# A change to a kernel

A Trainium2 kernel in raw Bass. Each change is traced through the code before it is run; then its result is given, and at the end why.

## The inputs

From the reference program:

~~~python
D_MODEL = 1024
BATCH = 1
SEQ = 512
DEPTH = 1
CHUNK = 64
Q_BLOCK = 128
DA_HEADS = 4
DA_HEAD_DIM = 64
DA_WIDTH = DA_HEADS * 2 * DA_HEAD_DIM
SB_HEADS = 8
SB_HEAD_DIM = 64
SB_WIDTH = SB_HEADS * SB_HEAD_DIM
MIX_WIDTH = DA_WIDTH + SB_WIDTH
IN_WIDTH = 3 * DA_WIDTH + 3 * SB_WIDTH
REL_BUCKETS = 32
REL_MAX_DIST = 128
N_GROUPS = 4
EXPERTS_PER_GROUP = 8
N_EXPERTS = N_GROUPS * EXPERTS_PER_GROUP
TOP_K = 2
EXPERT_HIDDEN = 512
MOE_BLOCK = 256
EPS = 1e-6
CTX_LEN = 256
GRID_W = 64
FOURIER_GROUPS = 4
FOURIER_GROUP_DIM = 128
FOURIER_WIDTH = FOURIER_GROUPS * FOURIER_GROUP_DIM
MLA_HEADS = 8
QK_NOPE_DIM = 64
QK_ROPE_DIM = 32
V_HEAD_DIM = 64
Q_LORA_RANK = 256
KV_LORA_RANK = 128
MIX_WIDTH_2 = FOURIER_WIDTH + MLA_HEADS * V_HEAD_DIM
KV_COL = FOURIER_WIDTH + Q_LORA_RANK
IN_WIDTH_2 = FOURIER_WIDTH + Q_LORA_RANK + KV_LORA_RANK + QK_ROPE_DIM
D_FF = -(-8 * D_MODEL // (3 * 256)) * 256
ROPE_BASE = 10000.0
NORM_EPS = 1e-6
_drawn_inputs = setup_inputs
def setup_inputs(seed=0):
    out = dict(first_inputs(seed))
    for name, value in second_inputs(seed + 1).items():
        if name != "x":
            out[name + "_2"] = value
    return out
def setup_inputs(seed=0):
    import zlib
    import numpy as np
    out = dict(_drawn_inputs(seed))
    spreads = {}
    factors = {'qn_g': 2.677,
     'kn_g': 3.153,
     'lam_q1': 62.068,
     'sb_out_g': 2.824,
     'b_router_g': 53.608,
     'b_router_e': 6.544,
     'ctx_2': 3.155,
     'g_q_a_2': 8.0,
     'g_kv_a_2': 2.978,
     'lam_k2': 2.77,
     'subln_g': 4.071,
     'g_ffn': 2.86,
     'b_ada_2': 3.83,
     'g_post_mix_2': 4.877,
     'g_pre_ffn_2': 3.261,
     'g_post_ffn_2': 4.54}
    for name, (base, spread) in spreads.items():
        noise = np.random.default_rng([zlib.crc32(name.encode()), seed]).standard_normal(out[name].shape)
        drawn = base * np.exp(spread * noise) if base else spread * noise
        out[name] = __import__('jax').numpy.asarray(drawn.astype(out[name].dtype))
    for name, factor in factors.items():
        out[name] = (out[name] * factor).astype(out[name].dtype)
    return out
~~~

## The kernel

This version passes the check below. Parts that the changes do not touch are left out, as marked.

~~~python
from contextlib import ExitStack
import numpy as np
import concourse.bass as bass
from concourse import mybir
F32 = mybir.dt.float32
F32R = mybir.dt.float32r
SBUF_BYTES = 229376
I32 = mybir.dt.int32
ALU = mybir.AluOpType
ACT = mybir.ActivationFunctionType
AX = mybir.AxisListType.X
EPS = 1e-6
NSLOT = 5
SLOT = 4096
CAP = 64
NE = 32
NOVF = 15
NTILE = NE + NOVF
NCOL = NTILE + 1
NOBODY = 99999.0
NEG = -1e30
LN_EXP = 6
PROJ = (3, 4, 5, 2, 0, 1)
N_PARAM = 927
C_ID, C_BLK, C_ONE, C_NTRI, C_NONE, C_STRI, C_REV, C_IOTA, C_IE, C_THR, C_PERM, C_I99, C_THH, C_FOLD, C_TOK, C_END = (
    0, 128, 256, 384, 512, 640, 768, 896, 1024, 1056, 1064, 1192, 1200, 1208, 1272, 1276)
class Steps:
    def __init__(self, e, sem):
        self.e, self.sem, self.n = e, sem, 0
    def __call__(self, ins):
        self.n += 1
        ins.then_inc(self.sem, 1)
        self.e.wait_ge(self.sem, self.n)
def bc(a, n):
    return a.unsqueeze(len(a.shape)).to_broadcast(list(a.shape) + [n])
def mid(a, n):
    return a.unsqueeze(1).to_broadcast([a.shape[0], n, a.shape[1]])
def each(a):
    return a.unsqueeze(1).unsqueeze(1).to_broadcast([128, 2, 4, 32])
def mm(e, o, l, r, first, last):
    return e.matmul(o, l, r, start=first, stop=last, skip_group_check=True)
def acc(e, o, pairs):
    for k, (l, r) in enumerate(pairs):
        m = mm(e, o, l, r, k == 0, k == len(pairs) - 1)
    return m
def three(e, o, lh, ll, rh, rl, first, last):
    mm(e, o, lh, rh, first, False)
    mm(e, o, lh, rl, False, False)
    return mm(e, o, ll, rh, False, last)
def program(nc, I, out):
    ctx = ExitStack()
    with ctx:
        body(nc, ctx, I, out)
def body(nc, ctx, I, out):
    base, end = {}, [-(-(SBUF_BYTES - nc.sbuf_bytes_remaining) // 32) * 32]
    def sb(name, shape, dt=F32):
        base[name] = end[0]
        end[0] += -(-4 * int(np.prod(shape[1:])) // 32) * 32
        assert end[0] <= SBUF_BYTES
        return nc.alloc_sbuf_tensor_at(name, shape, dt, offset=base[name])
    def again(name, shape, on, at=0):
        return nc.alloc_sbuf_tensor_at(name, shape, F32R, offset=base[on] + 4 * at)
    def sem(name):
        return ctx.enter_context(nc.semaphore(name))
    ring = sb("ring", [128, NSLOT, SLOT])
    X = sb("X", [128, 4, 1024])
    B1 = sb("B1", [128, 4096])
    B23 = sb("B23", [128, 12288])
    B2, B3 = B23[:, 0:4096], B23[:, 4096:12288]
    TO = sb("TO", [128, 4096])
    TMP = sb("TMP", [128, 4096])
    CST = sb("CST", [128, C_END])
    PRM = sb("PRM", [128, N_PARAM + 320])
# ... lines 74 to 79 stand in the diff
    tdram = nc.dram_tensor("table", (CAP * NCOL, 2), F32, kind="Internal").ap()
    xndram = nc.dram_tensor("xnormed", (512, 1024), F32, kind="Internal").ap()
    bdram = nc.dram_tensor("biasrow", (4, 640), F32, kind="Internal").ap()
    ident = CST[:, C_ID:C_ID + 128]
    blk = CST[:, C_BLK:C_BLK + 128]
    ones = CST[:, C_ONE:C_ONE + 128]
    ntri = CST[:, C_NTRI:C_NTRI + 128]
    none = CST[:, C_NONE:C_NONE + 128]
    stri = CST[:, C_STRI:C_STRI + 128]
    rev = CST[:, C_REV:C_REV + 128]
    iota = CST[:, C_IOTA:C_IOTA + 128]
    iexp = CST[:, C_IE:C_IE + 32]
    thr, thh = CST[:, C_THR:C_THR + 7], CST[:, C_THH:C_THH + 7]
    i99 = CST[:, C_I99:C_I99 + 8]
    perm = CST[:, C_PERM:C_PERM + 128]
    tok = CST[:, C_TOK:C_TOK + 4]
    fold, fold_t = (CST[:, C_FOLD + 32 * k:C_FOLD + 32 * k + 32] for k in range(2))
    at = [0]
    def prm(n):
        at[0] += n
        assert at[0] <= N_PARAM + 320
        return PRM[:, at[0] - n:at[0]]
    g_attn, g_ffn, g_pre, g_pref, g_post, g_postf = (prm(8) for _ in range(6))
    qg, kg, sbg, slg, kvg = (prm(1) for _ in range(5))
    qag = prm(2)
    bada = prm(48)
    cc = prm(16).rearrange("p (k r) -> p k r", r=2)
    lam = prm(256)
    brt = prm(36)
    WR = prm(512).rearrange("p (c n) -> p c n", c=8)
    RB = prm(4)[0:32, :]
    assert at[0] == N_PARAM
    MOD = prm(96).rearrange("p (k r) -> p k r", r=2)
    Am = prm(16).rearrange("p (k r) -> p k r", r=2)
    Af = prm(8)
    GPm, GPf = prm(8), prm(8)
    ss, rs = prm(4), prm(4)
    sso, rso = prm(16), prm(16)
    nlam = prm(1)
    lt = prm(4)
    mx, nm, zz, rz = (prm(6) for _ in range(4))
    S = prm(8).rearrange("p (j t) -> p j t", j=2)
    small = prm(64)
    epsc = prm(1)
    incl = prm(32)
    xn = B1[:, :].rearrange("p (t n) -> p t n", t=4)
    junk, JX = TMP[:, 0:1024], TMP[:, 1024:2048]
    OHB = TMP[0:32, 3072:3712]
    brs = B3[0:4, 6144:6784]
    HH, HL = (again(n, [128, 8, 512], o) for n, o in (("HH", "B23"), ("HL", "TO")))
    dq, dk, sq, sk = (B3[:, 2048 * m:2048 * m + 2048].rearrange("p (m n) -> p m n", m=4) for m in range(4))
    dv = B1[:, 0:2048].rearrange("p (t n) -> p t n", t=4)
    sv = B1[:, 2048:4096].rearrange("p (t n) -> p t n", t=4)
    INIT = B1[0:64, 0:2 * NCOL].rearrange("p (n w) -> p n w", w=2)
    ADA_AT = {1: 0, 4: 1, 6: 2, 9: 3, 11: 4, 13: 5}
    SK_BANKS, DV_BANKS = (4, 5, 6, 3), (4, 5, 6, 3)
    UH, UL = ([again(f"{n}{k}", [128, 1024], "ring", SLOT * 3 + 2048 * k + a) for k in range(2)] for n, a in (("UH", 0), ("UL", 1024)))
    NORM = [ring[:, 0, 1280:1792], LW[:, 0:512]]
    TB = TO[:, 0:2048].rearrange("p (h n) -> p h n", h=4)
    SSQ = B2[:, 3584:4096]
    OD = TO[:, 2048:4096].rearrange("p (t n) -> p t n", t=4)
    CS = MISC[:, 0:256].rearrange("p (k r) -> p k r", r=32)
    lj, jk = MISC[:, 256:320], MISC[:, 320:448]
    ce = small[:, 0:16].rearrange("p (k r) -> p k r", r=2)
    AD = [TMP[:, 2048 + 512 * g:2560 + 512 * g] for g in range(2)] + [B2[:, 2048 + 512 * g:2560 + 512 * g] for g in range(2)]
    Z0 = small[:, 32:48]
    E = [[TMP[:, 1024 * k + 512 * j:1024 * k + 512 * j + 512] for j in range(2)] for k in range(3)]
    WT = [TMP[:, 3072 + 512 * k:3584 + 512 * k] for k in range(2)]
    DA = [(qt, h) for qt in (3, 2, 1, 0) for h in range(4)]
    oT = B3[:, 4096:6144].rearrange("p (m n) -> p m n", m=4)
    LP = [TMP[:, 1280 * k:1280 * k + 1280] for k in range(2)]
    AE = [TMP[:, 2560:3840], ring[:, 4, 2560:3840], ring[:, 0, 0:1280]]
    LH = [again(f"LH{k}", [128, 1280], "ring", SLOT * 4 + 1280 * k) for k in range(2)]
    LL = [again(f"LL{k}", [128, 1280], "TMP", 1280 * k) for k in range(2)]
    TRI = again("TRI", [128, 256], "TMP", 3840)
    ntr, nor = TRI[:, 0:128], TRI[:, 128:256]
    off = [0, 512, 896, 1152]
    grp = [(0, 512), (512, 896), (896, 1280)]
    split = [(0, 512), (512, 896), (896, 1152)]
    blocks = [[0], [1], [2, 3]]
    odv = TO[:, 2048:4096].rearrange("p (g n) -> p g n", n=128)
# ... lines 161 to 164 left out
    h2T = B3[:, 0:4096].rearrange("p (c n) -> p c n", c=8)
# ... lines 166 to 181 left out
    hcT = TO[:, 0:2048].rearrange("p (c n) -> p c n", c=8)
    crows = TO[:, 2048:4096].rearrange("p (t n) -> p t n", t=2)
# ... lines 184 to 201 left out
    WX = [B3[:, 0:4096], B2, ring[:, 3, :]]
# ... lines 203 to 215 left out
    DR = [B2[:, 128 * k:128 * k + 128] for k in range(4)]
    FT = B3[:, 0:1281]
    FCOS, FSIN = [FT[:, 257 * k:257 * k + 257] for k in range(2)], [FT[:, 514 + 255 * k:769 + 255 * k] for k in range(2)]
    FMID = FT[0:1, 1024:1281]
    CW, SW = B3[:, 2048:2560], B3[:, 2560:3072]
    Vv = B3[:, 4352:7424].rearrange("p (t n) -> p t n", t=6)
    KV = B3[:, 7424:7936]
    catT = B2.rearrange("p (c n) -> p c n", c=8)
    RC, RSn = TMP[:, 3072:3584], TMP[:, 3584:4096]
    qa = TO[:, 0:1024].rearrange("p (m n) -> p m n", m=2)
    QSQ, qden = [TMP[:, 0:512], TMP[:, 512:1024]], TMP[:, 0:512]
    QB = [ring[0:96, 3, 512 * h:512 * h + 512] for h in range(8)]
    KB = [ring[0:96, 4, 768 * h:768 * h + 768] for h in range(5)] + [TO[0:96, 1024 + 768 * h:1792 + 768 * h] for h in range(3)]
    KR = KB[0][64:96, :]
    KVc = ring[:, 4, 3840:4096]
    kraw_c, kraw = TO[:, 3328:3584], TO[:, 3584:4096]
    RT = LW[:, 0:512]
    KSQ, KDEN = TMP[:, 1024:1536], TMP[:, 1536:2048]
    xr, ur = TMP[:, 0:512], TMP[:, 512:1024]
    gpm = TO[:, 0:1024]
    gpf = TMP[:, 3072:4096]
    DG = [B2[:, 2048 + 512 * n:2560 + 512 * n] for n in range(4)]
    UT = [TMP[:, 0:512], TMP[:, 2048:2560]]
    UO = [TMP[:, 2560:2816], TMP[:, 2816:3072]]
    AG, FS = [TMP[:, 512:1024], TMP[:, 1024:1536]], TMP[:, 1536:2048]
    AM = [B3[0:1, 1408:1536], B3[0:1, 1536:1664]]
    PT = [B[:, 0:3072].rearrange("p (k n) -> p k n", k=6) for B in (B1, B3)]
    E2 = [TMP[:, 768 * k:768 * k + 768] for k in range(3)]
    sc = 96.0 ** -0.5
    yt = TMP[:, 1024:2048]
    XH, XL = (again(n, [128, 8, 512], "ring", SLOT * k) for n, k in (("XH", 3), ("XL", 4)))
    WH = [again(f"WH{k}", [128, 2048], o, 0) for k, o in enumerate(("B1", "TO"))]
    WL = [again(f"WL{k}", [128, 2048], o, 2048) for k, o in enumerate(("B1", "TO"))]
    xn3 = B3[:, 4096:8192].rearrange("p (t n) -> p t n", t=4)
    HF = [TMP[:, 2048 + 256 * k:2304 + 256 * k] for k in range(4)]
    aT = B23[:, 0:11264].rearrange("p (f n) -> p f n", f=22)
    SG = [TMP[:, 2048 + 512 * k:2560 + 512 * k] for k in range(2)]
    items, I_PROJ, I_ADA = [], [], {}
    for n in range(24):
        if n % 4 == 0:
            I_PROJ.append(len(items))
            items.append(I["w_in"][PROJ[n // 4]])
        if n in ADA_AT:
            I_ADA[ADA_AT[n]] = len(items)
            items.append(I["w_ada_2"][ADA_AT[n]])
    for b in range(6, 12):
        I_ADA[b] = len(items)
        items.append(I["w_ada_2"][b])
    ada_of = {i: b for b, i in I_ADA.items()}
    I_WO = len(items)
    items += [I["w_o"][h] for h in range(2)]
    I_EXP = len(items)
    use = []
    for x in range(NE):
        use += [(x, 0), (x, 1)]
        if 2 <= x < NE - 2 and x % 2 == 0:
            use += [(x - 2, 2), (x - 2, 3)]
    use += [(NE - 4, 2), (NE - 4, 3), (None, None), (NE - 2, 2), (NE - 2, 3)]
    item_of = {u: I_EXP + n for n, u in enumerate(use)}
    for x, part in use:
        if x is None:
            items.append(I["w_in_2"][:, 0:3328])
        elif part < 2:
            items.append(I["w13"][2 * x + part])
        else:
            items.append(I["w2"].rearrange("e p (h n) -> h e p n", h=2)[part - 2, x:x + 2].rearrange("r p n -> p r n"))
    i1 = item_of[None, None]
    iw, i0 = len(items), len(items) + 1
    items += [I["w_b_2"], I["w_in_2"][:, 3328:7424]]
    I_OUT = len(items)
    items += [I["w_out_2"][h] for h in range(2)]
    I_GU = len(items)
    items += [I["w_gu_2"][b] for b in range(11)]
    I_DN = len(items)
    items += [I["w_down_2"][:, 4096 * b:min(4096 * b + 4096, 22528)] for b in range(6)]
    turns = []
    for x in range(NE):
        turns += [(x, 0), (x, 1)]
        if 2 <= x < NE - 2 and x % 2 == 0:
# ... lines 295 to 303 stand in the diff
        if i < I_EXP:
# ... lines 305 to 311 stand in the diff
        if i == I_OUT:
            line_up = [where[i1], where[iw], where[i0]]
        k = LAST_SLOTS[i - i0 - 1] if i >= i0 + 1 - len(LAST_SLOTS) and i <= i0 else line_up[0]
        line_up.remove(k)
        line_up.append(k)
        if i in order:
            freed[k] = order[i]
        before.append(max([j for j in range(i) if where[j] == k], default=None))
        where.append(k)
        count[k] += 16
        landed.append(count[k])
# ... lines 323 to 329 stand in the diff
    W1, W0 = slot(i1, 8, 416), slot(i0, 8, 512)
    WQ = slot(iw, 2, 768)
    WKV = slot_at(iw, 1536, 2560)
# ... lines 333 to 339 stand in the diff
        sem(n) for n in ("prm_in", "cst_in", "ohb_in", "brow_out", "tbr_in", "zero_out"))
    x_sq, xs_act = sem("x_sq"), sem("xs_act")
    eps_set, zero_set, x_rstd, xn_act, xn_dve, qg_set, brow_mm, brow_cp = (
        sem(n) for n in ("eps_set", "zero_set", "x_rstd", "xn_act", "xn_dve", "qg_set", "brow_mm", "brow_cp"))
    xT_mm, hT_hi, hT_lo, proj_hi, proj_lo, proj_mm = (
        sem(n) for n in ("xT_mm", "hT_hi", "hT_lo", "proj_hi", "proj_lo", "proj_mm"))
    dn_act, dn_mm, dqk_out, dv_out, sq_out, sk_out, sv_out = (
        sem(n) for n in ("dn_act", "dn_mm", "dqk_out", "dv_out", "sq_out", "sk_out", "sv_out"))
    tb_set, lam_dot, lam_exp, lam_set, cs_exp, cs_set = (
        sem(n) for n in ("tb_set", "lam_dot", "lam_exp", "lam_set", "cs_exp", "cs_set"))
    da_r, da_q = sem("da_r"), sem("da_q")
    da_s, da_max, da_exp, da_w, da_T, da_wt, da_o, od_out = (
        sem(n) for n in ("da_s", "da_max", "da_exp", "da_w", "da_T", "da_wt", "da_o", "od_out"))
    ada_mm, ada_row, ada_T, ada_mod, mod_set = (sem(n) for n in ("ada_mm", "ada_row", "ada_T", "ada_mod", "mod_set"))
    tri_set, sb_z, sb_log, sb_relu, sb_lsel, sb_split, sb_s, sb_exp, sb_asel, sb_o, sb_oT = (
        sem(n) for n in ("tri_set", "sb_z", "sb_log", "sb_relu", "sb_lsel", "sb_split", "sb_s", "sb_exp", "sb_asel", "sb_o", "sb_oT"))
    sbn_act, sbn_mm, sbn_out, od_sq, od_rs, od_nrm, od_T, od_hi, od_lo, so_hi, so_lo = (
        sem(n) for n in ("sbn_act", "sbn_mm", "sbn_out", "od_sq", "od_rs", "od_nrm", "od_T", "od_hi", "od_lo", "so_hi", "so_lo"))
    wo_hi, wo_lo, wo_mm, x1 = (sem(n) for n in ("wo_hi", "wo_lo", "wo_mm", "x1"))
    h2_sq, h2_rs, h2_T, h2c_act, h2c_dve, h2n, lg_mm, lg_cp, lg_T, rt_step, ms_set, rank_mm, s0_set = (
        sem(n) for n in ("h2_sq", "h2_rs", "h2_T", "h2c_act", "h2c_dve", "h2n", "lg_mm", "lg_cp", "lg_T", "rt_step", "ms_set", "rank_mm", "s0_set"))
    eg_sub, e2_sub, eg_exp, gate_set, si_set = (sem(n) for n in ("eg_sub", "e2_sub", "eg_exp", "gate_set", "si_set"))
    oh_set, ga_mm, ga_xt, up_mm, up_sl, up_hg, hg_T, ht_cp, dn_mm2, yh_set, yl_set = (
        sem(n) for n in ("oh_set", "ga_mm", "ga_xt", "up_mm", "up_sl", "up_hg", "hg_T", "ht_cp", "down_mm", "yh_set", "yl_set"))
    tbl_out, tbl_in, idx_set, xn_out, xg_zero, row_set, cm_mm, cm_add = (
        sem(n) for n in ("tbl_out", "tbl_in", "idx_set", "xn_out", "xg_zero", "row_set", "cm_mm", "cm_add"))
    xg_in, pair_set = sem("xg_in"), sem("pair_set")
    up_half, dn_half, tail_mm, xo_sq = (sem(n) for n in ("up_half", "dn_half", "tail_mm", "xo_sq"))
    cleared = sem("cleared")
    ctx_in, cr_act, cr_dve, cT_mm, cT_dve = (sem(n) for n in ("ctx_in", "cr_act", "cr_dve", "cT_mm", "cT_dve"))
    cx_mm, cx_act, cx_dve = (sem(n) for n in ("cx_mm", "cx_act", "cx_dve"))
    go_dve, go_pe, go_act, ov_dve, ov_pe, ov_act, ov_wa, ov_wb, ov_w2, ov_step, ov_done = (
        sem(n) for n in ("go_dve", "go_pe", "go_act", "ov_dve", "ov_pe", "ov_act", "ov_wa", "ov_wb", "ov_w2", "ov_step", "ov_done"))
    spent = x_in + [prm_in, cst_in, ohb_in, brow_out, tbr_in, zero_out, eps_set, x_rstd, x_sq, xs_act, xn_act, xn_dve, qg_set, brow_mm, brow_cp,
                    xT_mm, hT_hi, hT_lo, proj_hi, proj_lo, proj_mm, dn_act, dn_mm, dqk_out, dv_out, sq_out, sk_out, sv_out,
                    tb_set, lam_dot, lam_exp, lam_set, cs_exp, cs_set, da_s, da_max, da_exp, da_w, da_q, da_r, da_T, da_wt, da_o, od_out,
                    ada_mm, ada_row, ada_T, ada_mod, tri_set, sb_z, sb_log, sb_relu, sb_lsel, sb_split, sb_s, sb_exp,
                    sb_asel, sb_oT, sbn_act, sbn_mm, sbn_out, od_sq, od_rs, od_nrm, od_T, od_hi, od_lo, so_hi, so_lo, wo_hi, x1,
                    sb_o, wo_lo, wo_mm, h2_sq, h2_rs, h2_T, h2c_act, h2c_dve, lg_mm, lg_cp, lg_T]
    again_ = iter(spent)
    ft_in, rope_in, out_done = (next(again_) for n in ("ft_in", "rope_in", "out_done"))
    xo_act, xo_T, hT_dve, hT_act = (next(again_) for n in ("xo_act", "xo_T", "hT_dve", "hT_act"))
    qa_mm, qa_act, qa_dve, qn_mm, kv_mm, kr_act, kvn_act, kvn_mm, kvn_dve = (
        next(again_) for n in ("qa_mm", "qa_act", "qa_dve", "qn_mm", "kv_mm", "kr_act", "kvn_act", "kvn_mm", "kvn_dve"))
    qr_mm, q_dve, q_act, kr_mm, kr_dve, pos_mm, pos_act, pos_dve, tu_mm, tu_dve = (
        next(again_) for n in ("qr_mm", "q_dve", "q_act", "kr_mm", "kr_dve", "pos_mm", "pos_act", "pos_dve", "tu_mm", "tu_dve"))
    v_mm, v_act, k_mm, k_dve, k_act, kr_pool = (next(again_) for n in ("v_mm", "v_act", "k_mm", "k_dve", "k_act", "kr_pool"))
    dg_set, sp_mm, sp_cp, cw_mm, cw_cp, fi_mm, fi_cp, eo_set, fc_mm, fc_cp, ft_mm, ft_cp, fo_cp = (
        next(again_) for n in ("dg_set", "sp_mm", "sp_cp", "cw_mm", "cw_cp", "fi_mm", "fi_cp", "eo_set", "fc_mm", "fc_cp", "ft_mm", "ft_cp", "fo_cp"))
    ml_s, ml_max, ml_e, ml_n, ml_T, ml_pt, ml_o, ml_cat = (
        next(again_) for n in ("ml_s", "ml_max", "ml_e", "ml_n", "ml_T", "ml_pt", "ml_o", "ml_cat"))
    wout_mm, gm_act, gm_dve, x3_act, x3n = (next(again_) for n in ("wout_mm", "gm_act", "gm_dve", "x3_act", "x3n"))
    h3_T, h3_act, h3_dve, h3_hi, h3_lo = (next(again_) for n in ("h3_T", "h3_act", "h3_dve", "h3_hi", "h3_lo"))
    gu_last, last_mm, gf_u = (sem(n) for n in ("gu_last", "last_mm", "gf_u"))
    ws_hi, ws_lo, gu_mm, sg_act, at_dve, as_hi, as_lo, down_mm, gf_act, gf_dve = (
        next(again_) for n in ("ws_hi", "ws_lo", "gu_mm", "sg_act", "at_dve", "as_hi", "as_lo", "ffn_down_mm", "gf_act", "gf_dve"))
    def consumed(j):
        if j in ada_of:
            return ada_mm, ada_of[j] + 1
        if j < I_WO:
            return proj_lo, 4 * I_PROJ.index(j) + 4
        if j < I_EXP:
            return wo_lo, 4 * (j - I_WO) + 4
        if j < I_OUT and j in (i1, iw, i0):
            return (kv_mm, 2) if j == i1 else (k_mm, 4) if j == iw else (fi_mm, 4)
        if j < I_OUT:
            x, part = use[j - I_EXP]
            return (up_half, up_mm, dn_half, dn_mm2)[part], x // 2 + 1 if part >= 2 else x + 1
        if j < I_GU:
            return wout_mm, 8
        if j < I_DN:
            return ws_lo, 2 * (j - I_GU) + 2
        return ws_lo, 22 + 2 * (j - I_DN) + 2
    def passes(step):
        def go(e):
            n = e.alloc_register("passes")
            e.reg_load(n, SMI[0:1, 8:9])
            with e.If_ne(n, 0):
                with e.Fori(0, e.snap(n, min_val=1, max_val=NOVF)):
                    step(e)
        return go
    def sp_pass(e):
        for s in (go_dve, go_pe, go_act):
            e.sem_inc(s, 1)
        e.wait_ge(ov_dve, 1)
        x = e.value_load(icell[:, 0:1], min_val=0, max_val=NE - 1)
        for h, w_in in enumerate((ov_wa, ov_wb)):
            e.dma_start(WX[h], I["w13"].rearrange("(e h) p n -> h e p n", h=2)[h, bass.ds(x, 1)].rearrange("e p n -> p (e n)")).then_inc(w_in, 16)
        e.dma_start(WX[2], I["w2"][bass.ds(x, 1)].rearrange("e p n -> p (e n)")).then_inc(ov_w2, 16)
        e.wait_ge(ov_dve, 6)
        for s in (ov_dve, ov_pe, ov_act, ov_wa, ov_wb, ov_w2):
            e.sem_clear(s)
    def sync(e):
        def load(i):
            n = items[i].shape[1:]
            to = slot_at(i, 0, n[0]) if len(n) == 1 else slot_at(i, 0, 4096).rearrange("p (r n) -> p r n", r=2)
            e.dma_start(to, items[i]).then_inc(slot_in[where[i]], 16)
        for t in range(4):
            e.dma_start(X[:, t, :], I["x"][0, 128 * t:128 * t + 128, :]).then_inc(x_in[t], 16)
        e.dma_start(slot_at(0, 0, 1024), items[0][:, 0:1024]).then_inc(unit0_in, 16)
        e.dma_start(PRM[:, 0:N_PARAM], I["PRM"]).then_inc(prm_in, 16)
        e.dma_start(slot_at(0, 1024, 4096), items[0][:, 1024:4096]).then_inc(slot_in[where[0]], 16)
        for i in range(1, 4):
            load(i)
        e.wait_ge(brow_cp, 2)
        e.dma_start(bdram, brs).then_inc(brow_out, 16)
        e.wait_ge(brow_out, 16)
        for i in range(4, I_ADA[8]):
            e.wait_ge(*consumed(before[i]))
            load(i)
        e.wait_ge(proj_mm, 24)
        for h in range(4):
            e.dma_start(TB[:, h, :], bass.AP(tensor=bdram.tensor, offset=640 * h, ap=[[1, 128], [1, 512]])).then_inc(tbr_in, 16)
        e.wait_ge(sb_o, 4)
# ... lines 454 to 474 stand in the diff
                    e.sem_clear(s)
                e.nop().then_inc(cleared, 1)
            if i == I_EXP + 72:
                e.wait_ge(*consumed(last_in_TO))
                e.dma_start(crows, I["ctx_2"][0].rearrange("(t p) n -> p t n", p=128)).then_inc(ctx_in, 16)
            e.wait_ge(*consumed(before[i]))
            load(i)
        e.wait_ge(dn_mm2, NE // 2 - 1)
        e.wait_ge(si_set, 1)
        passes(sp_pass)(e)
        e.nop().then_inc(ov_done, 1)
        e.dma_start(FT, I["FT"]).then_inc(ft_in, 16)
        e.wait_ge(tail_mm, 16)
        e.dma_start(TMP[:, 3072:4096], I["ROPE"]).then_inc(rope_in, 16)
        for i in range(I_OUT, len(items)):
            e.wait_ge(*consumed(before[i]))
            load(i)
        for k in range(4):
            for c, n in ((slice(0, 1024), 2),) if k < 3 else ((slice(0, 512), 1), (slice(512, 1024), 2)):
                e.wait_ge(gf_dve, 2 * k + n)
                e.dma_start(out[0, 128 * k:128 * k + 128, c], X[:, k, c]).then_inc(out_done, 16)
        e.wait_ge(out_done, 16 * 5)
    def gpsimd(e):
        e.wait_ge(xT_mm, 8)
        e.memset(INIT[:, :, 0], NOBODY).then_inc(zero_set, 1)
        e.memset(INIT[:, :, 1], 0.0).then_inc(zero_set, 1)
        def select(d):
            return e.affine_select(out=d, in_=d, compare_op=ALU.is_gt, fill=0.0, base=0, pattern=[[1, 128]], channel_multiplier=-1)
        for i in range(9):
            for g in (2, 1, 0):
                if i < 8:
                    e.wait_ge(sb_relu, 3 * i + 3 - g)
                    for c in blocks[g]:
                        select(LP[i % 2][:, off[c]:off[c] + 128]).then_inc(sb_lsel, 1)
                if i >= 1:
                    e.wait_ge(sb_exp, 3 * (i - 1) + 3 - g)
                    for c in blocks[g]:
                        select(AE[(i - 1) % 3][:, off[c]:off[c] + 128]).then_inc(sb_asel, 1)
        e.wait_ge(si_set, 1)
        e.wait_ge(gate_set, 2)
        for k in range(4):
            for j in range(2):
                e.indirect_dma_start(out=tdram, out_offset=bass.IndirectOffsetOnAxis(ap=SI[:, j, k:k + 1], axis=0),
                                     in_=SRC[:, k, j, :], in_offset=None).then_inc(tbl_out, 16)
        e.wait_ge(idx_set, 1)
        e.wait_ge(xn_out, 16)
        for p in range(2, NE // 2):
            e.wait_ge(ga_mm, 2 * p)
            e.memset(XG, 0.0).then_inc(xg_zero, 1)
            e.wait_ge(xg_zero, p - 1)
            e.indirect_dma_start(out=XG, out_offset=None, in_=xndram, in_offset=bass.IndirectOffsetOnAxis(ap=IDX[:, p:p + 1], axis=0),
                                 bounds_check=511, oob_is_err=False).then_inc(xg_in, 16)
        e.wait_ge(cleared, 1)
        e.wait_ge(kr_dve, 3)
        e.wait_ge(cx_dve, 3)
        e.wait_ge(qa_dve, 2)
        for h in range(1, 8):
            e.tensor_copy(KB[h][64:96, :], KR).then_inc(kr_pool, 1)
    def pe_pass(e):
        e.wait_ge(go_pe, 1)
        e.sem_clear(go_pe)
        e.wait_ge(ht_cp, NE)
        e.wait_ge(cm_add, 4 * NE - 8)
        e.wait_ge(ov_dve, 1)
        for c in range(8):
            m = acc(e, P[0][:, 64 * c:64 * c + 64], [(xn[:, i, 128 * c:128 * c + 128], OX[0][:, i, :]) for i in range(4)])
        m.then_inc(ov_pe, 1)
        for k in range(4):
            for d in range(2):
                m = mm(e, P[5][64 * d:64 * d + 64, 128 * k:128 * k + 128], OGX[:, k, :], ident, True, True)
        m.then_inc(ov_pe, 1)
        e.wait_ge(ov_dve, 2)
        e.wait_ge(ov_wa, 16)
        e.wait_ge(ov_wb, 16)
        for c in range(8):
            for j, r in enumerate((64, 0)):
                m = mm(e, P[2][r:r + 64, :], XX[:, c, :], WXU[c // 4][:, j, c % 4, :], c == 0, c == 7)
        m.then_inc(ov_pe, 1)
        e.wait_ge(ov_dve, 3)
        for f in range(4):
            m = e.transpose(P[4][:, 64 * f:64 * f + 64], HX[:, 128 * f:128 * f + 128], ident[0:64, 0:64])
        m.then_inc(ov_pe, 1)
        e.wait_ge(ov_dve, 4)
        e.wait_ge(ov_w2, 16)
        for f in range(4):
            for h in range(2):
                m = mm(e, P[6][64 * h:64 * h + 64, :], TX[:, f, :], WX2[:, h, f, :], f == 0, f == 3)
        m.then_inc(ov_pe, 1)
        e.wait_ge(ov_dve, 5)
        e.wait_ge(ov_act, 2)
        for k in range(4):
            for h in range(2):
                m = mm(e, P[2 * k + h], OGT[64 * h:64 * h + 64, 128 * k:128 * k + 128], YX[64 * h:64 * h + 64, :], True, True)
        m.then_inc(ov_pe, 1)
    def tensor(e):
# ... lines 570 to 579 left out
        def ada_product(b):
            w, o = slot(I_ADA[b], 8, 512), P[7 if b < 6 else 5]
# ... lines 582 to 586 left out
            e.wait_ge(slot_in[where[I_ADA[b]]], landed[I_ADA[b]])
# ... lines 588 to 596 left out
        for n in range(16):
            kind, u = n // 4, n % 4
            hi, lo = UH[n % 2][:, :], UL[n % 2][:, :]
            if kind < 2:
                hi, lo = (w.rearrange("p (c n) -> p c n", c=8) for w in (hi, lo))
# ... lines 602 to 606 left out
                for c in range(8):
# ... lines 608 to 611 left out
                    m = three(e, P[SK_BANKS[u] if kind else n], hi[:, c, :], lo[:, c, :], HH[:, c, :], HL[:, c, :], c == 0, c == 7)
# ... lines 613 to 618 left out
            else:
                hi, lo = (w.rearrange("p (c n) -> p c n", c=2) for w in (hi, lo))
# ... lines 621 to 625 left out
                for k in range(4):
# ... lines 627 to 632 left out
                    for c in range(2):
                        q = slice(128 * k, 128 * k + 128)
                        m = three(e, P[k if kind == 2 else DV_BANKS[k]], HH[:, 2 * u + c, q], HL[:, 2 * u + c, q], hi[:, c, :], lo[:, c, :],
# ... lines 636 to 639 left out
        def place(i, c):
            lo = 256 if c == 3 else 0
            return P[3 * (i % 2) + min(c, 2)][:, lo:lo + 512 - 128 * c]
# ... lines 643 to 648 left out
        def projection(j):
            n = 16 + j
            hi, lo = (w[n % 2][:, :].rearrange("p (c n) -> p c n", c=8) for w in (UH, UL))
# ... lines 652 to 654 left out
            for c in range(8):
                m = three(e, P[6], hi[:, c, :], lo[:, c, :], HH[:, c, :], HL[:, c, :], c == 0, c == 7)
# ... lines 657 to 720 left out
        def out_part(n, k):
            h, u = WO[n]
            hi, lo = (w[n % 2][:, :].rearrange("p (c n) -> p c n", c=2) for w in (UH, UL))
# ... lines 724 to 735 left out
            for c in range(2):
                q = slice(128 * k, 128 * k + 128)
                m = three(e, P[WO_BANKS[h][k]], rh[:, 2 * (u % 2) + c, q], rl[:, 2 * (u % 2) + c, q], hi[:, c, :], lo[:, c, :],
# ... lines 739 to 859 left out
        def down_pair(p, h):
            i = item_of[2 * p, 2 + h]
            w = slot_at(i, 0, 4096).rearrange("p (r f n) -> p r f n", r=2, f=4)
            e.wait_ge(slot_in[where[i]], landed[i])
# ... lines 864 to 896 left out
        for x in range(NE):
# ... lines 898 to 903 left out
            e.wait_ge(slot_in[where[i]], landed[i])
            for c in range(8):
# ... lines 906 to 909 left out
                if c == 4:
                    e.wait_ge(slot_in[where[j]], landed[j])
# ... lines 912 to 961 left out
        e.wait_ge(slot_in[where[i1]], landed[i1])
# ... lines 963 to 975 left out
        e.wait_ge(slot_in[where[iw]], landed[iw])
# ... lines 977 to 1071 left out
        e.wait_ge(slot_in[where[i0]], landed[i0])
# ... lines 1073 to 1114 left out
        for i in range(35):
# ... lines 1116 to 1140 left out
            if i in (32, 33):
                h = i - 32
                e.wait_ge(slot_in[where[I_OUT + h]], landed[I_OUT + h])
# ... lines 1144 to 1234 left out
    def scalar(e):
# ... lines 1236 to 1259 left out
        def proj_high(n):
            w, u = slot(I_PROJ[n // 4], 8, 512), n % 4
            src = w[:, 2 * u:2 * u + 2, :] if n // 4 in (2, 3) else w[:, :, 128 * u:128 * u + 128]
            if n < 4:
                src = slot(I_PROJ[0], 8, 128, 1024 * u)
            if n == 0:
                e.wait_ge(unit0_in, 16)
            elif u == 0 or n == 1:
                e.wait_ge(slot_in[where[I_PROJ[n // 4]]], landed[I_PROJ[n // 4]])
# ... lines 1269 to 1291 left out
        def logs(i, g):
            lo, hi = grp[g]
            d, n = LP[i % 2][:, lo:hi], 9 * i + 3 * (2 - g)
# ... lines 1295 to 1297 left out
            e.activation(d, P[3 * (i % 2) + g][:, 0:hi - lo], ACT.Abs).then_inc(sb_log, 1)
# ... lines 1299 to 1302 left out
        def exps(y, g):
            lo, hi = grp[g]
# ... lines 1305 to 1307 left out
            e.activation(AE[y % 3][:, lo:hi], P[3 * (y % 2) + g][:, 0:hi - lo], ACT.Exp).then_inc(sb_exp, 1)
# ... lines 1309 to 1334 left out
        def wo_high(n):
            h, u = WO[n]
            if n % 4 == 0:
                e.wait_ge(slot_in[where[I_WO + h]], landed[I_WO + h])
# ... lines 1339 to 1342 left out
            e.activation(UH[n % 2][:, :].rearrange("p (c n) -> p c n", c=2), slot(I_WO + h, 8, 512)[:, 2 * u:2 * u + 2, :],
# ... lines 1344 to 1434 left out
        for x in range(NE):
            if x == 24:
                ln_exp_table()
                e.wait_ge(ctx_in, 16)
                for k in range(2):
                    e.activation(TO[:, 0:1024], crows[:, k, :], ACT.Square, accum_out=sso[:, k:k + 1]).then_inc(cr_act, 1)
# ... lines 1441 to 1594 left out
        def ffn_high(n):
            if n < 22:
                i = I_GU + n // 2
                src = slot(i, 16, 128, 2048 * (n % 2))
            else:
                i = I_DN + (n - 22) // 2
                src = slot(i, 2, 1024, 2048 * (n % 2))
            if n % 2 == 0:
                e.wait_ge(slot_in[where[i]], landed[i])
# ... lines 1604 to 1705 left out
    def vector(e):
# ... lines 1707 to 1719 left out
        def proj_low(n):
            w, u = slot(I_PROJ[n // 4], 8, 512), n % 4
            src = w[:, 2 * u:2 * u + 2, :] if n // 4 in (2, 3) else w[:, :, 128 * u:128 * u + 128]
            if n < 4:
                src = slot(I_PROJ[0], 8, 128, 1024 * u)
            hi, lo = (x[n % 2][:, :].rearrange("p (c n) -> p c n", c=src.shape[1]) for x in (UH, UL))
            e.wait_ge(proj_hi, n + 1)
            minus(lo, src, hi).then_inc(proj_lo, 1)
# ... lines 1728 to 1781 left out
        for i in range(10):
            for g in (2, 1, 0):
                if i < 8:
                    k, (lo, hi), (a, b) = i % 2, grp[g], split[g]
                    d, n = LP[k][:, lo:hi], 3 * i + 2 - g
                    e.wait_ge(sb_log, 3 * n + 3)
                    e.scalar_tensor_tensor(out=d, in0=P[3 * k + g][:, 0:hi - lo], scalar=0.0, in1=d, op0=ALU.max,
# ... lines 1789 to 1824 left out
        def wo_low(n):
            h, u = WO[n]
            hi, lo = (x[n % 2][:, :].rearrange("p (c n) -> p c n", c=2) for x in (UH, UL))
            e.wait_ge(wo_hi, n + 1)
            minus(lo, slot(I_WO + h, 8, 512)[:, 2 * u:2 * u + 2, :], hi).then_inc(wo_lo, 1)
# ... lines 1830 to 2213 left out
        def ffn_low(n):
            if n < 22:
                src = slot(I_GU + n // 2, 16, 128, 2048 * (n % 2))
            else:
                src = slot(I_DN + (n - 22) // 2, 2, 1024, 2048 * (n % 2))
            hi, lo = (w[n % 2][:, :].rearrange("p (c n) -> p c n", c=src.shape[1]) for w in (WH, WL))
            e.wait_ge(ws_hi, n + 1)
            minus(lo, src, hi).then_inc(ws_lo, 1)
# ... lines 2222 to 2303 left out
    c[:, C_IE:C_IE + 32] = np.arange(32)[None, :]
    c[:, C_THR:C_THR + 7] = CAP * np.arange(1, 8)[None, :]
    c[:, C_THH:C_THH + 7] = CAP * np.arange(1, 8)[None, :] - 0.5
    c[:, C_I99:C_I99 + 8] = np.arange(8)[None, :] - 99
    for i in range(128):
        h = (i // 8) % 2
        c[i + 8 if h == 0 else i - 8, C_PERM + i] = -1 if h == 0 else 1
    c[:, C_TOK:C_TOK + 4] = p[:, None] + 128 * np.arange(4)[None, :]
    c[:, C_FOLD:C_FOLD + 32] = np.tile(np.eye(32), (4, 1))
    c[:, C_FOLD + 32:C_FOLD + 64] = np.tile(c[0:32, C_PERM:C_PERM + 32], (4, 1))
    rel = np.arange(640) - 511
    n = np.abs(rel)
    nf = np.maximum(n, 1).astype(f)
    large = 8 + (np.log(nf / f(8)) / f(np.log(16.0)) * f(8)).astype(np.int32)
    bucket = np.where(rel > 0, 16, 0) + np.where(n < 8, n, np.minimum(large, 15))
    ohb = (np.arange(32)[:, None] == bucket[None, :]).astype(f)
    ohb[:, :639] = ohb[:, 638::-1].copy()
    q = np.arange(512)
    a = 2 * np.pi * (np.outer(q[:257], q[:257]) % 512) / 512
    cos, sin = (np.cos(a) / 256).astype(f), (np.sin(a) / 256).astype(f)
    ft = np.zeros((128, 1281), f)
    for k in range(2):
        ft[:, 257 * k:257 * k + 257] = cos[128 * k:128 * k + 128]
        ft[:, 514 + 255 * k:769 + 255 * k] = sin[128 * k:128 * k + 128, 1:256]
    ft[0, 1024:1281] = cos[256]
    inv = f(10000.0) ** (-np.arange(8, dtype=f) / f(8))
    rope = np.zeros((32, 1024), f)
    for i in range(32):
        pos = (q // 64 if i < 16 else q % 64).astype(f)
        ang = pos * inv[i % 8]
        rope[i, 0:512], rope[i, 512:1024] = np.cos(ang), np.sin(ang)
    return {"CST": c, "OHB": ohb, "FT": ft, "ROPE": np.tile(rope, (4, 1))}
_INS = ["x", "ctx_2"]
def packed(a):
    def cols(v):
        return v.reshape(-1, 128).T
    def twice(v):
        return np.concatenate([v.reshape(-1), v.reshape(-1)])[:, None]
    def every(*vs):
        v = np.concatenate([v.reshape(-1) for v in vs])
        return np.broadcast_to(v[None, :], (128, v.size))
    rb = np.zeros((128, 4), a["rel_bias"].dtype)
    rb[0:32] = a["rel_bias"]
    wr = np.zeros((1024, 64), a["w_router_g"].dtype)
    wr[:, 0:4], wr[:, 4:36] = a["w_router_g"][0], a["w_router_e"][0]
    return np.ascontiguousarray(np.concatenate([
        cols(a["g_attn"]), cols(a["g_ffn"]), cols(a["g_pre_mix_2"]), cols(a["g_pre_ffn_2"]), cols(a["g_post_mix_2"]),
        cols(a["g_post_ffn_2"]), twice(a["qn_g"]), twice(a["kn_g"]), twice(a["sb_out_g"]), cols(a["subln_g"]),
        cols(a["g_kv_a_2"]), cols(a["g_q_a_2"]), cols(a["b_ada_2"]),
        np.stack([cols(a["c_2"]), cols(a["c_ctx_2"])], axis=2).reshape(128, 16),
        every(a["lam_q1"], a["lam_k1"], a["lam_q2"], a["lam_k2"]), every(a["b_router_g"], a["b_router_e"]),
        wr.reshape(8, 128, 64).transpose(1, 0, 2).reshape(128, 512), rb], axis=1))
def tiles(w, n):
    k, m = w.shape
    return np.ascontiguousarray(w.reshape(k // 128, 128, m // n, n).transpose(2, 1, 0, 3).reshape(m // n, 128, k // 128 * n))
def parted(w, n):
    h = w.reshape(w.shape[0], 8, -1)
    return np.concatenate([h[..., :n].reshape(w.shape[0], -1), h[..., n:].reshape(w.shape[0], -1)], axis=1)
def weights(a):
    gu = np.concatenate([tiles(a[n][0], 128)[:, :, None] for n in ("w_gate_2", "w_up_2")], axis=2)
    w_in_2, w_f = a["w_in_2"][0], a["w_fourier_2"][0]
    turn = 2 * np.pi * np.outer(np.arange(128), np.arange(128)) / 128
    f_c = np.concatenate([np.cos(turn), np.sin(turn)], axis=1).astype(w_f.dtype)
    w13 = np.stack([np.concatenate([tiles(w, 512) for w in a[n][0]]).reshape(NE, 128, 2, 2048) for n in ("w1", "w3")], axis=3)
    w13 = np.ascontiguousarray(w13.transpose(0, 2, 1, 3, 4).reshape(2 * NE, 128, 4096))
    w_in = tiles(a["w_in"][0], 512)
    w_in[PROJ[0]] = w_in[PROJ[0]].reshape(128, 8, 4, 128).transpose(0, 2, 1, 3).reshape(128, 4096)
    return {
        "w_in": w_in, "w_ada_2": tiles(a["w_ada_2"][0], 512), "w_o": tiles(a["w_o"][0], 512),
        "w13": w13,
        "w2": np.ascontiguousarray(np.concatenate([tiles(w, 1024) for w in a["w2"][0]])
                                   .reshape(NE, 128, 4, 2, 512).transpose(0, 1, 3, 2, 4)).reshape(NE, 128, 4096),
        "w_in_2": np.concatenate([tiles(w_in_2[:, 512:928], 416)[0], tiles(w_in_2[:, 0:512], 512)[0]], axis=1),
        "w_b_2": np.concatenate([tiles(parted(a["w_q_b_2"][0], 64), 768)[0], tiles(parted(a["w_kv_b_2"][0], 64), 1024)[0],
                                 w_f.transpose(1, 0, 2).reshape(128, 512), f_c], axis=1),
        "w_out_2": tiles(a["w_out_2"][0], 512),
        "w_gu_2": np.ascontiguousarray(gu.reshape(11, 2, 128, 2048).transpose(0, 2, 1, 3).reshape(11, 128, 4096)),
        "w_down_2": tiles(a["w_down_2"][0], 1024)[0],
    }
# ... lines 2383 to 2389 stand in the diff
    host = {n: np.asarray(a) for n, a in inputs.items()}
    given.update(weights(host))
    given["PRM"] = packed(host)
    for n, a in given.items():
        arrays[f"in_{n}"] = a
        I[n] = nc.dram_tensor(f"in_{n}", a.shape, mybir.dt.from_np(a.dtype), kind="ExternalInput").ap()
    out = nc.dram_tensor("out_0", (1, 512, 1024), F32, kind="ExternalOutput").ap()
    program(nc, I, out)
    r = _run(nc, [arrays], core_ids=[0])
    return r.results[0]["out_0"]
~~~

## The check

Each version is built for the chip and then run in the instruction-level simulator with its race detector on. The run must end, and the outputs must be finite and agree with the reference within bounds. A version can fail by a data race, a semaphore race, a deadlock, NaN or inf, wrong values, a read of memory that it has not written, or a refusal by the build. The simulator fills memory that was never written with NaN and refuses most reads of bytes that still belong to an earlier tile. The race detector takes semaphore waits and drains, with what follows from them, as order. Queue order serves between TensorE's matmuls and transposes, except in the row-tile case below; on another engine it does not order a compute instruction's write after an earlier compute instruction's read, whatever the distance. It also counts as data races, when nothing orders them, two engines on one PSUM bank and 32-partition quadrant, reads included; two matmuls from different row tiles of one tiling mode into one bank and quadrant; and two Pool instructions in which different Q7 cores both read or both write the same 16 partitions, the cores being counted from each operand's start partition. A wait on an engine's compute instruction covers its earlier compute instructions. Most reads of SBUF or PSUM bytes last written under another tensor's name are refused, padding included.

## Change 1, to the kernel above

~~~diff
--- before.py
+++ after.py
@@ -74,6 +74,7 @@
     LW = sb("LW", [128, 512])
     SMI = sb("SMI", [128, 28], I32)
     MISC = sb("MISC", [128, 448])
+    MORE = sb("MORE", [128, SLOT])
     ps = ctx.enter_context(nc.psum_tensor("ps", [128, 8, 512], F32))
     psf = ps[:, :, :].rearrange("p b n -> p (b n)")
     P = [ps[:, b, :] for b in range(8)]
@@ -295,9 +296,9 @@
             turns += [(x - 2, 2), (x - 2, 3)]
     turns += [(NE - 4, 2), (NE - 4, 3), (NE - 2, 2), (NE - 2, 3), (None, None)]
     order = {item_of[u]: n for n, u in enumerate(turns)}
-    FIRST_SLOTS, LAST_SLOTS, LEAVE_TO = [1, 2, 0, 4, NSLOT + 2, NSLOT + 1, 3, NSLOT], (1, 2), I_EXP + 61
+    FIRST_SLOTS, LAST_SLOTS, LEAVE_TO = [NSLOT + 3, 1, 2, 0, 4, NSLOT + 2, NSLOT + 1, 3, NSLOT], (1, 2), I_EXP + 61
     where, before, landed = [], [], []
-    line_up, count = [], [0] * (NSLOT + 3)
+    line_up, count = [], [0] * (NSLOT + 4)
     early = [0, 1, 2, 4, 1, 0, 4, 1, 2, 4, 1, 2, 1, 2, 0, 4, 1, 2, 0, 4]
     freed = {}
     for i in range(len(items)):
@@ -305,7 +306,7 @@
             line_up = [early[i]]
         if i == I_EXP:
             line_up = FIRST_SLOTS
-        if I_EXP + 8 <= i < iw:
+        if I_EXP + 9 <= i < iw:
             line_up.sort(key=freed.get)
         if i == LEAVE_TO:
             line_up.remove(NSLOT + 2)
@@ -323,7 +324,7 @@
     last_in_TO = max(j for j in range(len(items)) if where[j] == NSLOT + 2)
     def slot_at(i, lo, hi):
         k = where[i]
-        return ring[:, k, lo:hi] if k < NSLOT else (B3[:, 0:4096], B3[:, 4096:8192], TO)[k - NSLOT][:, lo:hi]
+        return ring[:, k, lo:hi] if k < NSLOT else (B3[:, 0:4096], B3[:, 4096:8192], TO, MORE)[k - NSLOT][:, lo:hi]
     def slot(i, n, cols, at=0):
         return slot_at(i, at, at + n * cols).rearrange("p (c n) -> p c n", c=n)
     ADA_DA = {i: 6 + i // 2 for i in range(0, 12, 2)}
@@ -333,7 +334,7 @@
     WF, FC = slot_at(iw, 2560, 3072), slot_at(iw, 3072, 3328)
     wv = WKV[:, 512:1024]
     WO2 = [slot(I_OUT + h, 8, 512) for h in range(2)]
-    slot_in = [sem(f"slot{k}_in") for k in range(NSLOT + 3)]
+    slot_in = [sem(f"slot{k}_in") for k in range(NSLOT + 4)]
     x_in = [sem(f"x{t}_in") for t in range(4)]
     unit0_in = sem("unit0_in")
     prm_in, cst_in, ohb_in, brow_out, tbr_in, zero_out = (
@@ -454,21 +455,22 @@
         e.wait_ge(dn_mm, 8)
         load(I_ADA[8])
         load(I_ADA[9])
-        for i in range(I_ADA[10], I_EXP + 2):
+        for i in range(I_ADA[10], I_EXP):
             e.wait_ge(*consumed(before[i]))
             load(i)
-        for i in range(I_EXP + 2, I_EXP + 4):
+        load(I_EXP)
+        for i in range(I_EXP + 1, I_EXP + 5):
             e.wait_ge(*consumed(before[i]))
             load(i)
         e.wait_ge(wo_mm, 32)
-        load(I_EXP + 4)
         load(I_EXP + 5)
         load(I_EXP + 6)
+        load(I_EXP + 7)
         e.wait_ge(lg_mm, 1)
-        load(I_EXP + 7)
+        load(I_EXP + 8)
         e.wait_ge(h2n, 4)
         e.dma_start(xndram.rearrange("(t p) n -> p t n", p=128), xn).then_inc(xn_out, 16)
-        for i in range(I_EXP + 8, i0 + 1):
+        for i in range(I_EXP + 9, i0 + 1):
             if i == I_EXP + 48:
                 e.wait_ge(up_mm, 12)
                 for s in spent:
@@ -2383,7 +2385,7 @@
 def kernel(**inputs):
     import concourse.bacc as _bacc
     from concourse.bass_utils import run_bass_kernel_spmd as _run
-    nc = _bacc.Bacc("TRN2", target_bir_lowering=False, num_devices=1)
+    nc = _bacc.Bacc("TRN2", target_bir_lowering=False, num_devices=1, dynamic_dma_scratch_size=2048)
     arrays, I = {}, {}
     given = {n: np.ascontiguousarray(inputs[n]) for n in _INS}
     given.update(constants())
~~~

### Trace

1. The hunks, in order.
 - A new tile `MORE` [128, 4096] in SBUF.
 - `FIRST_SLOTS` gets slot 8 (`NSLOT + 3`) in front, and `count` grows to 9.
 - The sort by `freed` starts at I_EXP+9.
 - `slot_at` maps slot 8 to `MORE`.
 - `slot_in` gains a ninth semaphore.
 - In `sync`, load(I_EXP) has no wait, I_EXP+1..I_EXP+4 wait on `consumed(before[i])`, I_EXP+5..7 follow `wo_mm` 32, and I_EXP+8 follows `lg_mm` 1. The main loop starts at I_EXP+9.
 - `Bacc` gets `dynamic_dma_scratch_size=2048`.

2. Space, in bytes per partition:
 - ring 81920, X 16384, B1 16384, B23 49152, TO 16384, TMP 16384: 196608.
 - CST 5120, PRM 4992, LW 2048, SMI 128, MISC 1792: 210688.
 - MORE 16384: 227072.
 With 2048 of scratch the total is 229120, against 229376. It fits with 256 bytes spare if the scratch is the only reservation. With 16384 of scratch the old total was 227072, so the old code fits too.

3. Is the smaller scratch too small for the Pool DMAs? Eight scatters of 128 rows, at about 8 rows plus one completion per engine, make roughly 72 descriptors per ring. 2048 bytes at 16 bytes each hold 128. The gathers are paced by `ga_mm`. The Trainium skill (DMA) says rings live in an SBUF carveout; no overflow shows from these counts.

4. Item numbers. Twenty-four projection steps give 6 `w_in` and 6 `w_ada_2` items, then 6 more ada items, so I_WO = 18 and I_EXP = 20. `early` ends with 16→slot 1, 17→slot 2, 18→slot 0, 19→slot 4.

5. First expert loads. u is the index in `use`. u=0→8 (MORE, `before` None), 1→1 (before 16), 2→2 (17), 3→0 (18), 4→4 (19), 5→7 (TO), 6→6 (B3 high), 7→3, 8→5 (B3 low). Is a load left without its wait? load(I_EXP) touches only fresh `MORE`. Items 1..4 wait on their predecessors. TO, B3 high and ring 3 follow `wo_mm` 32, and B3 low follows `lg_mm` 1. These are the same buffers behind the same waits as in the old order, so this closes.

6. Middle trips. `turns` equals `use` until the tail, so sorting by `freed` is a plain rotation of nine. At u=48 the explicit `up_mm` 12 still stands before the clears. At u=61 the sorted line is [3,5,8,1,2,0,4,7,6]. TO was last used at u=59, part (20,1). Removing 7 leaves [3,5,8,1,2,0,4,6]. The `crows` load at u=72 waits on `consumed(last_in_TO)`, which now names u=59. That closes.

7. Tail of `use`. x=28 takes u=82,83 with w2 of 26 at 84,85; x=29 takes 86,87; x=30 takes 88,89; x=31 takes 90,91; then (28,2)=92, (28,3)=93, i1=94, (30,2)=95, (30,3)=96, then iw and i0. With period 8 from u=61:
 - u=93 → position 0 → slot 3.
 - u=94 (i1) → position 1 → slot 5, which is `B3[:, 0:4096]`.
 - u=95 → slot 8, and u=96 → slot 1.
 The old rotation of seven, [6,3,5,1,2,0,4], gave i1 slot 0, (30,2) slot 4, and (30,3) slot 6.

8. Does i1 in B3 low meet another user? `WX = [B3[:, 0:4096], B2, ring[:, 3, :]]` is written in `sp_pass`. After the pass `e.dma_start(FT, I["FT"])` writes `B3[:, 0:1281]`. i1 is read as `W1 = slot(i1, 8, 416)`, columns 0:3328, and is released by `kv_mm` 2. Before these writes `sync` waits on `dn_mm2` 15, not on `kv_mm`. `turns` puts i1's use after the last down pair. So both writes would destroy W1, and the `FT` write is unordered with its reads. This is a fault if the program gets that far.

9. The waits of the last loads. `LAST_SLOTS` gives iw slot 1 and i0 slot 2. The last item in slot 1 is now u=96 = (30,3). `consumed` returns `dn_mm2`, x//2+1 = 16. Formerly slot 1's last was u=92 = (28,2), giving `dn_half` 15, and slot 2's last was u=93 = (28,3), giving `dn_mm2` 15. So `sync` must now see `dn_mm2` 16 before it loads iw, and it reaches `passes(sp_pass)` only after iw and i0.

10. Can `dn_mm2` reach 16 before the overflow pass? `sp_pass` supplies `go_pe`, `go_dve` and `go_act`. `pe_pass` begins with `e.wait_ge(go_pe, 1)`. Where `tensor` calls the passes relative to `down_pair(15, ...)` is in left-out lines. The printed evidence is:
 - `sync` asks only `dn_mm2` NE//2-1 = 15 before the pass.
 - `pe_pass` waits explicitly on `ht_cp` NE = 32, which a finished last down pair would already have needed.
 - It waits on `cm_add` 4*NE-8 = 120, all pairs but the last.
 - The old layout kept w2 of pair 15 in slots 4 and 6, clear of all three `WX` buffers.
 All of this fits a pass that runs before the last down pair.

11. With that placement PE stands at `go_pe` with `dn_mm2` at 15, while `sync` stands at `dn_mm2` 16 before iw and has not issued `go_pe`. Neither moves. The cycle needs at least one overflow tile in `SMI[0:1, 8:9]`, or a wait of PE on `ov_done`. The inputs scale `b_router_g` by 53.6; if that makes the groups strongly uneven, 1024 choices against 64 per expert make overflow very likely.

12. Does i0 add anything? Slot 2 was last used at u=89 = (30,1), released by `up_mm` 31. This is already met, so only iw blocks.

13. Weighing. The early slots, the space and the TO hand-over hold. Two faults sit at the tail: the iw load waits for the last down pair before the pass is started, and i1 lies in B3 low, where `WX[0]` and `FT` land. The first is met earlier, since `sync` stops before it issues either B3 write. If the hidden call order put the pass after the last pair, the B3 race would show instead. The forecast is a hang.

Verdict before the run: it deadlocks (chance of passing: 3 in 100).

### Result

The version deadlocked.

~~~text
DeadlockException: Deadlock detected!
simulate(): machine quiescent with 5 timeline(s) still parked — deadlock:
  Core 0: PE waits for SP, SP waits for PE.
  The program has branches, so an instruction said to be still to come may never run.
  Core 0: PE is stuck at I-7900 (EventSemaphore, just before kernel.py:41): ov_done (Sem252) is 0 and must be >= 1. SP I-476 (EventSemaphore, just before kernel.py:488) would add 1, but comes 29 instructions after I-423, where SP is stuck.
  Core 0: SP is stuck at I-423 (DMACopy, kernel.py:437): down_mm (Sem216) is 15 and must be >= 16. PE I-7942 (Matmult, kernel.py:41) would add 1, but comes 37 instructions after I-7900, where PE is stuck.
  Core 0: DVE is stuck at I-3771 (EventSemaphore, just before kernel.py:2100): ov_done (Sem252) is 0 and must be >= 1. SP I-476 (EventSemaphore, just before kernel.py:488) would add 1, but comes 29 instructions after I-423, where SP is stuck.
  Core 0: PL is stuck at I-762 (EventSemaphore, just before kernel.py:534): hT_hi (Sem131) is 0 and must be >= 3. DVE I-3857 (TensorTensor, kernel.py:2144) would add 1, but comes 59 instructions after I-3771, where DVE is stuck; 2 more instructions would add to it.
  Core 0: ACT is stuck at I-1615 (EventSemaphore, just before kernel.py:1492): ov_done (Sem252) is 0 and must be >= 1. SP I-476 (EventSemaphore, just before kernel.py:488) would add 1, but comes 29 instructions after I-423, where SP is stuck.
~~~

## Trying a fix

Steps 9 and 11 found it: SP I-423 is the `iw` load, whose slot 1 `before` is (30,3), so it needs `down_mm` 16, while PE stands at `ov_done`. The repair tried here places (30,3) elsewhere; step 8's `i1` in `B3[:, 0:4096]` needs mending too.

~~~diff
--- before.py
+++ after.py
@@ -297,5 +297,5 @@
     turns += [(NE - 4, 2), (NE - 4, 3), (NE - 2, 2), (NE - 2, 3), (None, None)]
     order = {item_of[u]: n for n, u in enumerate(turns)}
-    FIRST_SLOTS, LAST_SLOTS, LEAVE_TO = [NSLOT + 3, 1, 2, 0, 4, NSLOT + 2, NSLOT + 1, 3, NSLOT], (1, 2), I_EXP + 61
+    FIRST_SLOTS, LAST_SLOTS, LEAVE_TO = [NSLOT + 3, 1, 2, 0, 4, NSLOT + 2, NSLOT + 1, 3, NSLOT], (0, 4, NSLOT + 3, 1, 2), I_EXP + 61
     where, before, landed = [], [], []
     line_up, count = [], [0] * (NSLOT + 4)
~~~

The five places put i1, (30,2), (30,3), iw and i0 in slots 0, 4, 8, 1 and 2. Their predecessors are (31,0), (31,1), (29,1), (30,0) and (30,1), all up products that end before the pass. None of these slots overlaps `WX` or `FT`, and `I_OUT` again starts from 0, 1, 2. Slots 3 and 6 end with pair 14, covered by `dn_mm2` 15. The risk is a hidden tail user or the smaller DMA scratch. Chance of passing: 88 in 100.

The patched version passed the check.

The run confirms that the build, the waits and the values hold with the five fixed slots; the patched version was not run on a chip. The patch cures the cycle and gives up only the oldest-release choice for i1, (30,2) and (30,3). Loading `iw` below the `ov_done` increment would also break the cycle, but leave i1 in B3 low. The smaller scratch was not tested alone.

## Why change 1 failed

The rule comes from the message: each queue waits for an increment that stands behind the other's wait. A load that `sync` issues before `ov_done` may only wait for work that an engine, here PE, finishes before its own wait on `ov_done`. Before the change slot 1 kept to that, since `iw` followed (28,2), of pair 14.

A chip would hang too: the debugging page of the Trainium skill lists unsatisfiable semaphore waits as a cause of hangs.

The trace in hindsight. The forecast was right. Step 9 decided it with `dn_mm2` 16, and step 10 inferred from the printed waits, the call order itself being left out, that the last down pair comes late. The message confirms that order.

Step 11 is false in "PE stands at `go_pe`": PE is stuck on `ov_done`. Since SP never reached `sp_pass`, PE likely skipped the pass, so "overflow very likely" did not hold in this run. The step's alternative, a wait on `ov_done`, is the true one.

Step 8's second fault, i1 in B3 low under the `FT` write, agrees with the printed lines but was not run. The patched version lacks it, with i1 in slot 0. Step 3's descriptor count was an estimate.

To carry over. When a buffer joins a slot rotation, recompute the last holder of every slot fixed by hand. Then check that its release does not stand behind a signal that the loading queue issues only after that load.
